# Mix block: the q and u projections move to the paired 512-column products, and the attention and gating steps beside them are re-timed

A Trainium2 kernel in Tile, reviewed for correctness before it was run.

## The reference

~~~python
import math
import jax, jax.numpy as jnp
from jax import lax
import numpy as np
D_MODEL = 1024
BATCH = 1
SEQ = 256
DEPTH = 2
D_FF = 2816
HEAD_DIM = 64
N_Q_HEADS = 16
N_KV_HEADS = 2
Q_PER_KV = N_Q_HEADS // N_KV_HEADS
ATTN_WIDTH = N_Q_HEADS * HEAD_DIM
KV_WIDTH = N_KV_HEADS * HEAD_DIM
WINDOW = 128
ATTN_BLOCK = 128
SGU_CHUNK = 128
SGU_GROUPS = 8
SGU_GROUP_CH = 128
SGU_WIDTH = SGU_GROUPS * SGU_GROUP_CH
IN_SPLIT_SIZES = (ATTN_WIDTH, KV_WIDTH, KV_WIDTH, SGU_WIDTH, SGU_WIDTH, D_MODEL, D_MODEL)
IN_WIDTH = sum(IN_SPLIT_SIZES)
IN_SPLIT_POINTS = tuple(int(p) for p in np.cumsum(IN_SPLIT_SIZES)[:-1])
RMS_EPS = 1e-6
LN_EPS = 1e-5
MASK_VALUE = -1e30
kernel_name = "hybrid_swa_sink_gmlp_macaron_sandwich"
def rms_norm(x, g):
    x32 = x.astype(jnp.float32)
    y = x32 * lax.rsqrt(jnp.mean(x32 * x32, axis=-1, keepdims=True) + RMS_EPS)
    return (y * g.astype(jnp.float32)).astype(x.dtype)
def layer_norm(x, g, b):
    x32 = x.astype(jnp.float32)
    mu = jnp.mean(x32, axis=-1, keepdims=True)
    xc = x32 - mu
    y = xc * lax.rsqrt(jnp.mean(xc * xc, axis=-1, keepdims=True) + LN_EPS)
    return (y * g.astype(jnp.float32) + b.astype(jnp.float32)).astype(x.dtype)
def swiglu(x, w1, w2):
    g, u = jnp.split(x @ w1, 2, axis=-1)
    return (jax.nn.silu(g) * u) @ w2
def sliding_window_attention(q, k, v, sinks):
    B, S, _ = q.shape
    nb = S // ATTN_BLOCK
    qb = q.reshape(B, nb, ATTN_BLOCK, N_KV_HEADS, Q_PER_KV, HEAD_DIM).astype(jnp.float32)
    kb = k.reshape(B, nb, ATTN_BLOCK, N_KV_HEADS, HEAD_DIM)
    vb = v.reshape(B, nb, ATTN_BLOCK, N_KV_HEADS, HEAD_DIM)
    kpad = jnp.zeros_like(kb[:, :1])
    vpad = jnp.zeros_like(vb[:, :1])
    k2 = jnp.concatenate([jnp.concatenate([kpad, kb[:, :-1]], axis=1), kb], axis=2).astype(jnp.float32)
    v2 = jnp.concatenate([jnp.concatenate([vpad, vb[:, :-1]], axis=1), vb], axis=2).astype(jnp.float32)
    scale = 1.0 / math.sqrt(HEAD_DIM)
    scores = jnp.einsum('bnqgrd,bnkgd->bngrqk', qb, k2) * scale
    qi = jnp.arange(ATTN_BLOCK)[:, None]
    kj = jnp.arange(2 * ATTN_BLOCK)[None, :]
    rel = qi + ATTN_BLOCK - kj
    band = (rel >= 0) & (rel < WINDOW)
    blk = jnp.arange(nb)[:, None, None]
    valid = band[None] & ((blk > 0) | (kj[None] >= ATTN_BLOCK))
    scores = jnp.where(valid[None, :, None, None], scores, MASK_VALUE)
    sink = sinks.astype(jnp.float32).reshape(1, 1, N_KV_HEADS, Q_PER_KV, 1)
    m = jnp.maximum(scores.max(axis=-1), sink)
    p = jnp.exp(scores - m[..., None])
    probs = p / (p.sum(axis=-1) + jnp.exp(sink - m))[..., None]
    out = jnp.einsum('bngrqk,bnkgd->bnqgrd', probs, v2)
    return out.reshape(B, S, ATTN_WIDTH).astype(q.dtype)
def spatial_gating(u, v, ln_g, ln_b, w_s, b_s):
    B, S, _ = u.shape
    nc = S // SGU_CHUNK
    vn = layer_norm(v, ln_g, ln_b).reshape(B, nc, SGU_CHUNK, SGU_GROUPS, SGU_GROUP_CH)
    causal = jnp.tril(jnp.ones((SGU_CHUNK, SGU_CHUNK), dtype=bool))
    w = jnp.where(causal[None], w_s, jnp.zeros_like(w_s))
    s = jnp.einsum('gts,bnsgc->bntgc', w, vn) + b_s.T[None, None, :, :, None]
    return u * s.reshape(B, S, SGU_WIDTH)
def setup_inputs(seed: int = 0) -> dict:
    key = jax.random.key(seed)
    ks = iter(jax.random.split(key, 32))
    f32 = jnp.float32
    def nrm(shape, fan_in, scale=1.0):
        return jax.random.normal(next(ks), shape, f32) * (scale * fan_in ** -0.5)
    def gain(shape):
        return 1.0 + 0.05 * jax.random.normal(next(ks), shape, f32)
    L, D = DEPTH, D_MODEL
    return {
        "x": jax.random.normal(next(ks), (BATCH, SEQ, D), f32),
        "ffn1_pre_g": gain((L, D)),
        "ffn1_w1": nrm((L, D, 2 * D_FF), D),
        "ffn1_w2": nrm((L, D_FF, D), D_FF),
        "ffn1_post_g": gain((L, D)),
        "mix_pre_g": gain((L, D)),
        "w_in": nrm((L, D, IN_WIDTH), D),
        "attn_sinks": 0.5 * jax.random.normal(next(ks), (L, N_Q_HEADS), f32),
        "sgu_ln_g": gain((L, SGU_WIDTH)),
        "sgu_ln_b": 0.02 * jax.random.normal(next(ks), (L, SGU_WIDTH), f32),
        "sgu_w": nrm((L, SGU_GROUPS, SGU_CHUNK, SGU_CHUNK), SGU_CHUNK, 0.5),
        "sgu_b": gain((L, SGU_GROUPS, SGU_CHUNK)),
        "w_attn_branch": nrm((L, ATTN_WIDTH, D), ATTN_WIDTH),
        "w_sgu_branch": nrm((L, SGU_WIDTH, D), SGU_WIDTH),
        "w_out": nrm((L, D, D), D),
        "mix_post_g": gain((L, D)),
        "ffn2_pre_g": gain((L, D)),
        "ffn2_w1": nrm((L, D, 2 * D_FF), D),
        "ffn2_w2": nrm((L, D_FF, D), D_FF),
        "ffn2_post_g": gain((L, D)),
    }
def reference(x, ffn1_pre_g, ffn1_w1, ffn1_w2, ffn1_post_g, mix_pre_g, w_in, attn_sinks,
              sgu_ln_g, sgu_ln_b, sgu_w, sgu_b, w_attn_branch, w_sgu_branch, w_out, mix_post_g,
              ffn2_pre_g, ffn2_w1, ffn2_w2, ffn2_post_g):
    for l in range(DEPTH):
        h = rms_norm(x, ffn1_pre_g[l])
        x = x + 0.5 * rms_norm(swiglu(h, ffn1_w1[l], ffn1_w2[l]), ffn1_post_g[l])
        h = rms_norm(x, mix_pre_g[l])
        z = h @ w_in[l]
        q, k, v, u_s, v_s, g_a, g_b = jnp.split(z, IN_SPLIT_POINTS, axis=-1)
        y_attn = sliding_window_attention(q, k, v, attn_sinks[l])
        y_sgu = spatial_gating(jax.nn.gelu(u_s, approximate=False), jax.nn.gelu(v_s, approximate=False),
                               sgu_ln_g[l], sgu_ln_b[l], sgu_w[l], sgu_b[l])
        merged = (jax.nn.sigmoid(g_a) * (y_attn @ w_attn_branch[l])
                  + jax.nn.sigmoid(g_b) * (y_sgu @ w_sgu_branch[l]))
        x = x + rms_norm(merged @ w_out[l], mix_post_g[l])
        h = rms_norm(x, ffn2_pre_g[l])
        x = x + 0.5 * rms_norm(swiglu(h, ffn2_w1[l], ffn2_w2[l]), ffn2_post_g[l])
    return x
_drawn_inputs = setup_inputs
def setup_inputs(seed=0):
    import zlib
    import numpy as np
    out = dict(_drawn_inputs(seed))
    spreads = {}
    factors = {'attn_sinks': 4.665, 'sgu_ln_g': 3.855, 'sgu_ln_b': 8.0}
    for name, (base, spread) in spreads.items():
        noise = np.random.default_rng([zlib.crc32(name.encode()), seed]).standard_normal(out[name].shape)
        drawn = base * np.exp(spread * noise) if base else spread * noise
        out[name] = __import__('jax').numpy.asarray(drawn.astype(out[name].dtype))
    for name, factor in factors.items():
        out[name] = (out[name] * factor).astype(out[name].dtype)
    return out
~~~

## The kernel before

This version passed the check below.

Parts that the change does not touch are left out, as marked.

~~~python
from contextlib import ExitStack
import concourse.bass as bass
import concourse.tile as tile
from concourse import mybir
from concourse._compat import with_exitstack
from concourse.masks import make_identity
F32 = mybir.dt.float32
F32R = mybir.dt.float32r
I32 = mybir.dt.int32
AF = mybir.ActivationFunctionType
ALU = mybir.AluOpType
PSUM = bass.MemoryType.PSUM
P = 128
D = 1024
KD = D // P
S = 256
NT = S // P
F = 2816
FC = F // P
FA = 4
DEPTH = 2
NH = 16
NKV = 2
HD = 64
G = 8
RMS_EPS = 1e-6
LN_EPS = 1e-5
MASK = -1e30
RING = 9
RAW = 4
STAG = 4
AHEAD = 7
HOLD = 4
LEAD = (9, 7, 5, 2)
LEAD_MIX = (6, 5, 4, 3)
AMONG = {1: "m8", 3: "n8"}
TURN = 1
TURN1 = 1
WARM = (11, 6)
ATTEND = (14, 20, 26, 32, 38, 44, 50, 56)
GELU = 1
GATING = 1
GATE = (31, 33)
@with_exitstack
def trunk(ctx: ExitStack, tc: tile.TileContext, a: dict, out: bass.AP):
    nc = tc.nc
    def pool(name, bufs, **kw):
        return ctx.enter_context(tc.tile_pool(name=name, bufs=bufs, **kw))
    const = pool("const", 1)
    rawp = pool("raw", RAW)
    ring = pool("ring", RING)
    xtp = pool("xt", 1)
    m8 = pool("m8", 6)
    n8 = pool("n8", 2)
    t4 = pool("t4", 2)
    t2 = pool("t2", 6)
    kvp = pool("kv", 1)
    gp = pool("gp", 2)
    lay = pool("lay", 1)
    tiny = pool("tiny", 4)
    tiny2 = pool("tiny2", 2)
    mm = pool("mm", 8, space=PSUM)
    ctx.enter_context(tc.manual_schedule())
    ids = [0]
    def new(p, shape, tag, dt=F32, **kw):
        ids[0] += 1
        return p.tile(shape, dt, tag=tag, name=f"{tag}_{ids[0]}", **kw)
    def f(ap):
        return ap.bitcast(F32)
    def flat(ap):
        return ap.rearrange("p a b -> p (a b)")
    class Stream:
        def __init__(self):
# ... lines 74 to 77 left out
            self.rest = None
            self.slip = False
            self.gain = {}
        def add(self, src, where="ring"):
# ... lines 82 to 90 left out
        def first(self):
            self.raw[0] = new(rawp, [P, 1024], "raw")
            both = new(m8, [P, 2, 1024], "m8", F32R)
            self.split[0] = both[:, 0, :], both[:, 1, :]
            self.loaded = self.ready = 1
            for b in halves():
                nc.sync.dma_start(self.raw[0][:, b], self.src[0][:, b])
                yield
            for i in range(2):
                self.high(0, (i,))
                yield
                self.lower(0, (i,))
                yield
            del self.raw[0]
            self.load(1 + RAW)
        def high(self, u, which=(0, 1)):
            h = self.split[u][0]
            if u not in self.gain:
                nc.scalar.copy(h, self.raw[u])
                return
            for i in which:
# ... lines 112 to 122 left out
        def upto(self, n, spare=0):
            while self.ready < min(n, len(self.src)):
# ... lines 125 to 130 left out
                if self.where[u] == "ring":
                    h, lo = new(ring, [P, 1024], "wh", F32R), new(ring, [P, 1024], "wl", F32R)
                else:
                    at = self.where[u]
                    both = new({"m8": m8, "n8": n8}[at], [P, 2, 1024], at, F32R)
                    h, lo = both[:, 0, :], both[:, 1, :]
                self.split[u] = (h, lo)
                self.high(u)
# ... lines 139 to 150 left out
        def __getitem__(self, u):
# ... lines 152 to 154 left out
            return self.split[u]
        def done(self, u):
            self.free += self.where[u] == "ring"
    st = Stream()
    def split(h, lo, src):
        nc.scalar.copy(h, src)
        nc.vector.tensor_tensor(out=lo, in0=src, in1=f(h), op=ALU.subtract)
    def halves():
        return [slice(h * 512, (h + 1) * 512) for h in range(2)]
    def square(parts, h, src):
        junk = new(t2, [P, 512], "t2")
        nc.scalar.activation(junk, src, AF.Square, accum_out=parts[:, h:h + 1])
    def rsqrt(sums):
        ys, ws = [], []
        for v, k in sums:
            y = new(tiny, [P, 1], "ry")
            nc.vector.tensor_scalar(out=y.bitcast(I32), in0=v.bitcast(I32), scalar1=-0.5,
                                    scalar2=float(0x5F3759DF + (k << 23)), op0=ALU.mult, op1=ALU.add)
            ys.append(y)
        for v, k in sums:
            w = new(tiny, [P, 1], "rw")
            nc.vector.tensor_scalar(out=w, in0=v, scalar1=-0.5 / 4.0 ** k, scalar2=None, op0=ALU.mult)
            ws.append(w)
        for _ in range(3):
            ts = []
            for y, w in zip(ys, ws):
                t = new(tiny, [P, 1], "rt")
                nc.vector.scalar_tensor_tensor(out=t, in0=y, scalar=w, in1=y, op0=ALU.mult, op1=ALU.mult)
                ts.append(t)
            for i, t in enumerate(ts):
                y = new(tiny, [P, 1], "ry")
                nc.vector.scalar_tensor_tensor(out=y, in0=t, scalar=1.5, in1=ys[i], op0=ALU.add, op1=ALU.mult)
                ys[i] = y
        return ys
    def total(parts):
# ... lines 190 to 192 left out
        return v
    def bank():
        return new(mm, [P, 512], "mm")
    def transpose4(src, c0):
        ps = bank().rearrange("p (a b) -> p a b", a=4)
        for k in range(4):
            nc.tensor.transpose(ps[:, k, :], src[:, (c0 + k) * P:(c0 + k + 1) * P], ident)
        return ps
    def rows_of(t):
        return slice(t * P, (t + 1) * P)
    def gain(name, l):
        g = new(gp, [P, D], "gain")
        nc.sync.dma_start(g, a[name][l:l + 1, :].partition_broadcast(P))
        return g
    def diagonal(rs):
        n = len(rs)
        dg = new(t2, [P, n, P], "t2")
        for i, r in enumerate(rs):
            nc.vector.tensor_scalar(out=dg[:, i, :], in0=ident, scalar1=r, scalar2=None, op0=ALU.mult)
        return dg
    def spread(dg):
        n = dg.shape[1]
        ps = bank()[:, 0:n * P]
        nc.tensor.matmul(ps, ones, flat(dg), start=True, stop=True)
        rb = new(t2, [P, n, P], "t2")
        nc.scalar.copy(flat(rb), ps)
        return rb
    def bc4(ap):
        return ap.unsqueeze(1).to_broadcast([P, 4, P])
    def passes(o, sh, sl, wh, wl, which, start, stop):
        every = ((sh, wh), (sh, wl), (sl, wh))
        for i in which:
            nc.tensor.matmul(o, every[i][0], every[i][1], start=start and i == 0, stop=stop and i == 2)
    def feature_major(o, u, ah, al):
        wh, wl = st[u]
        for k in range(KD):
            ks = slice(k * P, (k + 1) * P)
            nc.tensor.matmul(o, wh[:, ks], ah[:, k, :], start=(k == 0), stop=False)
            nc.tensor.matmul(o, wh[:, ks], al[:, k, :], start=False, stop=False)
            nc.tensor.matmul(o, wl[:, ks], ah[:, k, :], start=False, stop=(k == KD - 1))
        st.done(u)
    def row_major(o, u, m, ah, al):
        wh, wl = st[u]
        for t in range(NT):
            for i in range(2):
                k, ws = 2 * m + i, slice(i * 512, (i + 1) * 512)
                passes(o[t], ah[:, k, rows_of(t)], al[:, k, rows_of(t)], wh[:, ws], wl[:, ws], (0, 1, 2),
                       k == 0, k == KD - 1)
        st.done(u)
    def feature_pairs(os, us, both):
        wide = [[(o, st[u][0], flat(both[:, k]), k) for k in range(KD)] for o, u in zip(os, us)]
        narrow = [(o[:, 0:S], st[u][1], both[:, k, 0, :], k) for o, u in zip(os, us) for k in range(KD)]
        todo = [x for w in wide for x in w[:-1]] + narrow + [w[-1] for w in wide]
        for out_, w, x, k in todo:
            nc.tensor.matmul(out_, w[:, k * P:(k + 1) * P], x, start=(k == 0 and x.shape[1] == 2 * S),
                             stop=(k == KD - 1 and x.shape[1] == 2 * S))
        for u in us:
            st.done(u)
    class FirstFFN:
        def __init__(self, l, i, early=()):
            self.units = list(early)
            for u in range(len(early), 8):
                self.units.append(st.add(a[f"ffn{i}_w1"][l, u], "m8" if u < HOLD else "ring"))
            self.o = [None, None]
        def begin(self, t):
            self.o[t] = [bank(), bank()]
        def steps(self, t, xth, xtl):
            def one(half, k, which=(0, 1, 2)):
                h, lo = st[self.units[half * 4 + k // 2]]
                ws = slice(k % 2 * 512, (k % 2 + 1) * 512)
                passes(self.o[t][half], xth[:, k, rows_of(t)], xtl[:, k, rows_of(t)], h[:, ws], lo[:, ws],
                       which, k == 0, k == KD - 1)
                if t == 1 and k % 2 and 2 in which:
                    st.done(self.units[half * 4 + k // 2])
            hi = [lambda k=k: one(0, k, (0, 1)) for k in range(4)]
            lo = [lambda k=k: one(0, k, (2,)) for k in range(4)]
            rest = [lambda h=h, k=k: one(h, k, (0, 1, 2)) for h in range(2) for k in range(4 * (1 - h), KD)]
            def both():
                one(0, 5, (0, 1))
                for k in (4, 5):
                    one(0, k, (2,))
            rest[0:2] = [lambda: one(0, 4, (0, 1)), both]
            return hi, lo, rest, one
        late = 11
        turn0 = 10
        def finish(self, t, r, hts):
            o = self.o[t]
            s = new(t2, [P, 512], "t2")
            hh = new(t2, [P, 512], "t2")
            if r is None:
                nc.scalar.activation(s, o[0], AF.Silu)
# ... lines 284 to 290 left out
    class FirstMix:
# ... lines 292 to 295 left out
        def begin(self, t):
            self.o[t] = [bank(), bank()]
        def steps(self, t, xth, xtl):
            def one(k, which):
                h, lo = st[self.units[k]]
                for i in which:
                    for o, b in zip(self.o[t], halves()):
                        passes(o, xth[:, k, rows_of(t)], xtl[:, k, rows_of(t)], h[:, b], lo[:, b],
                               (i,), k == 0, k == KD - 1)
                if t == 1 and 2 in which:
                    st.done(self.units[k])
            def two(k):
                if k == 0:
                    self.kv[t] = bank()
                h, lo = st[self.units[8 + k // 4]]
                ws = slice(k % 4 * 256, (k % 4 + 1) * 256)
                passes(self.kv[t][:, 0:256], xth[:, k, rows_of(t)], xtl[:, k, rows_of(t)], h[:, ws], lo[:, ws],
                       (0, 1, 2), k == 0, k == KD - 1)
                if t == 1 and k % 4 == 3:
                    st.done(self.units[8 + k // 4])
            hi = [lambda k=k: one(k, (0, 1)) for k in range(4)]
            lo = [lambda k=k: one(k, (2,)) for k in range(4)]
            rest = [lambda k=k: one(k, (0, 1, 2)) for k in range(4, KD)] + [lambda k=k: two(k) for k in range(KD)]
            return hi, lo, rest
        late = 6
        turn0 = 2
        def finish(self, t, r, kv):
            vs, vv, kth, ktl, lng, lnb = kv
            sc = 1.0 if r is None else r
            o2 = self.kv[t]
            kd = new(t2, [P, NKV, 2, HD], "t2")
            ksrc = o2[:, P:2 * P].rearrange("p (g d) -> p g d", g=NKV)
            for i in range(2):
                nc.vector.tensor_scalar(out=kd[:, :, i, :], in0=ksrc, scalar1=sc, scalar2=None, op0=ALU.mult)
            for o, b in zip(self.o[t], halves()):
                nc.scalar.activation(vs[:, t, b], o, AF.Gelu, scale=sc)
            vsrc = o2[:, 0:P].rearrange("p (g d) -> p g d", g=NKV)
# ... lines 333 to 335 left out
            def turn():
                kp = bank()[:, 0:NKV * P].rearrange("p (a b) -> p a b", a=NKV)
                for g in range(NKV):
                    nc.tensor.transpose(kp[:, g, :], kd[:, g, :, :].rearrange("p r d -> p (r d)"), ident)
                nc.scalar.copy(kth[:, :, rows_of(t)], kp)
                sums = new(tiny2, [P, 2, 6], "st")
                for h in range(2):
                    nc.vector.bn_stats(sums[:, h, :], vs[:, t, h * 512:(h + 1) * 512])
                yield 1
                for r in range(2):
                    b = slice(r * HD, (r + 1) * HD)
                    nc.vector.tensor_tensor(out=ktl[r][b, :, rows_of(t)], in0=kp[b], in1=f(kth[b, :, rows_of(t)]),
                                            op=ALU.subtract)
                mv = new(tiny2, [P, 2], "mv")
                nc.vector.bn_aggr(mv, sums.rearrange("p a b -> p (a b)"))
                ve = new(tiny, [P, 1], "rv")
                nc.vector.tensor_scalar(out=ve, in0=mv[:, 1:2], scalar1=LN_EPS, scalar2=None, op0=ALU.add)
                rs, = rsqrt([(ve, 0)])
                yield 1
                nc.vector.scalar_tensor_tensor(out=vs[:, t, :], in0=vs[:, t, :], scalar=mv[:, 0:1], in1=lng,
                                               op0=ALU.subtract, op1=ALU.mult)
                yield 1
                nc.vector.scalar_tensor_tensor(out=vs[:, t, :], in0=vs[:, t, :], scalar=rs, in1=lnb,
                                               op0=ALU.mult, op1=ALU.add)
            return turn
    def project(units, lhs, k_post, gpost, gpre, nxt, xt, behind=None):
        n = len(units)
        n0 = n - STAG
        o = [[bank(), bank()] for _ in range(NT)]
        def one(t, c, h, b):
            lh, ll = lhs(c)
            wh, wl = st[units[c]]
            passes(o[t][h], lh[:, rows_of(t)], ll[:, rows_of(t)], wh[:, b], wl[:, b], (0, 1, 2), c == 0, c == n - 1)
        end = units[-1] + 1
        fence = end if nxt is None else nxt.first.units[-1] + 1
        lead = LEAD if n > KD else LEAD_MIX
        for c in range(n0):
            if behind:
                behind(c, 0)
            for t in range(NT):
                for h, b in enumerate(halves()):
                    one(t, c, h, b)
            st.done(units[c])
            if behind:
                behind(c, 1)
# ... lines 381 to 400 left out
        def head(t, between=None):
            for h in range(2):
                for c in range(n0, n):
                    if h == 1 and c == n - TURN and between:
                        between()
                    one(t, c, h, halves()[h])
                    if t == h == 1:
                        st.done(units[c])
                measure(t, h)
                if h == 0:
                    weigh_o(t, 0)
        if nxt is None:
# ... lines 413 to 416 left out
            r, = rsqrt([(total(parts[0]), k_post)])
            for h, b in enumerate(halves()):
                add(0, h, r)
                nc.sync.dma_start(out[rows_of(0), b], xs[0][:, b])
# ... lines 421 to 445 left out
            return None
        xth, xtl = xt
        first = nxt.first
        def turn(t, h):
# ... lines 450 to 452 left out
        def high(t, h, ps, pieces=1):
            n = 4 // pieces
            for k in range(0, 4, n):
                nc.scalar.copy(xth[:, h * 4 + k:h * 4 + k + n, rows_of(t)], ps[:, k:k + n, :])
        def low(t, h, ps):
            at = (slice(None), slice(h * 4, h * 4 + 4), rows_of(t))
            nc.vector.tensor_tensor(out=xtl[at], in0=ps, in1=f(xth[at]), op=ALU.subtract)
        head(0)
        r, = rsqrt([(total(parts[0]), k_post)])
# ... lines 462 to 472 left out
        first.begin(0)
        hi, lo, rest = first.steps(0, xth, xtl)[:3]
        for i, s in enumerate(hi):
            if i == TURN1:
                ps[1] = turn(0, 1)
# ... lines 478 to 483 left out
        nsq = [new(tiny2, [P, 2], "nsq") for _ in range(NT)]
        for h, b in enumerate(halves()):
            square(nsq[0], h, xs[0][:, b])
        add(1, 0, r1)
# ... lines 488 to 497 left out
        st.low()
        for i, s in enumerate(rest):
            if i == first.late:
                turned = [turn(1, h) for h in range(2)]
# ... lines 502 to 510 left out
        first.begin(1)
        hi, lo, rest = first.steps(1, xth, xtl)[:3]
        for i, s in enumerate(hi + lo):
            s()
            if i % 2 == 0:
                st.upto(min(st.ready + 1, first.units[-1] + 1 + AHEAD))
        for i, s in enumerate(rest):
            if i == 0:
                for h in range(2):
# ... lines 520 to 524 left out
            s()
            if i % 2:
                st.upto(min(st.ready + 1, first.units[-1] + 1 + AHEAD))
        return first.finish(1, None, nxt.into)
    class FFN:
        def __init__(self, l, i, early=()):
            self.l, self.i = l, i
            w1, w2 = a[f"ffn{i}_w1"][l], a[f"ffn{i}_w2"][l]
            self.first = FirstFFN(l, i, early)
            n = 2 * (FC - FA)
            self.cols = [st.add(w1[8 + u]) for u in range(n)]
            self.rows = [st.add(w2[u]) for u in range(FC)]
            self.into = None
            self.pre, self.post, self.k_post = f"ffn{i}_pre_g", f"ffn{i}_post_g", 4
        def prepare(self):
            self.into = [(new(m8, [P, 8, S], "m8", F32R), new(m8, [P, 8, S], "m8", F32R))]
        def lhs(self, c):
            return self.into[c // 8][0][:, c % 8, :], self.into[c // 8][1][:, c % 8, :]
        def middle(self, xt, xth, xtl, turn1, early):
            for _ in range(2):
                self.into.append((new(m8, [P, 8, S], "m8", F32R), new(m8, [P, 8, S], "m8", F32R)))
            for c in range(FA, FC):
                o = [bank(), bank()]
                us = self.cols[(c - FA) * 2:(c - FA) * 2 + 2]
                feature_pairs(o, us, xt)
                if c == FA + 2:
                    turn1()
                s = new(t2, [P, 512], "t2")
                y = s.rearrange("p (a b) -> p a b", a=2)
                for half in range(2):
                    nc.scalar.copy(y[:, half, :], o[half][:, S:2 * S])
                    nc.vector.tensor_tensor(out=y[:, half, :], in0=o[half][:, 0:S], in1=y[:, half, :], op=ALU.add)
                    if half == 0:
                        nc.scalar.activation(y[:, 0, :], y[:, 0, :], AF.Silu)
                nc.vector.tensor_tensor(out=y[:, 1, :], in0=y[:, 0, :], in1=y[:, 1, :], op=ALU.mult)
                st.upto(us[1] + 1 + AHEAD)
                hh, hl = self.lhs(c)
                split(hh, hl, s[:, S:2 * S])
                if c == FA + 2:
                    early()
    class Mix:
        def __init__(self, l):
            self.l = l
            w = a["w_in"][l]
            self.first = FirstMix(l)
            self.q = [st.add(w[10 + j]) for j in range(KD)]
            self.u = [st.add(w[18 + j]) for j in range(KD)]
            self.gb = [st.add(w[34 + j]) for j in range(KD)]
            self.sg = [st.add(a["w_sgu_branch"][l, j]) for j in range(KD)]
            self.ga = [st.add(w[26 + j]) for j in range(KD)]
            self.at = [st.add(a["w_attn_branch"][l, j]) for j in range(KD)]
            self.rows, self.among = [], []
            for j in range(KD):
# ... lines 578 to 596 left out
        def gating(self, g):
            vs = self.into[0]
            ps = bank().rearrange("p (a b c) -> p a b c", a=2, b=NT)
            for i in range(2):
                for n in range(NT):
                    nc.tensor.matmul(ps[:, i, n, :], vs[:, n, (g + i) * P:(g + i + 1) * P], self.wt[:, g + i, :],
                                     start=True, stop=True)
            yield 1
            y = new(t2, [P, 2, NT, P], "t2")
            nc.vector.tensor_tensor(out=y, in0=ps, in1=self.sb[:, g:g + 2, :].unsqueeze(2).to_broadcast([P, 2, NT, P]),
                                    op=ALU.add)
            yf = y.rearrange("p a n t -> p a (n t)")
            nc.vector.tensor_tensor(out=yf, in0=yf, in1=self.ut[:, g:g + 2, :], op=ALU.mult)
            yield 1
            nc.scalar.copy(self.ysh[:, g:g + 2, :], yf)
            yield 1
            nc.vector.tensor_tensor(out=self.ysl[:, g:g + 2, :], in0=yf, in1=f(self.ysh[:, g:g + 2, :]),
                                    op=ALU.subtract)
        def attend(self, g, n, heads):
# ... lines 616 to 619 left out
            qs = rows_of(n)
            s = [bank().rearrange("p (a b) -> p a b", a=2) for _ in range(2)]
            for i in range(2):
                for r in range(2):
                    q_ = qs_[r][:, heads[0] // 2 + i, qs]
                    if n == 0:
                        nc.tensor.matmul(s[r][:, i, :], q_, keys[:, r:r + 2, g, 0:nk], start=True, stop=True)
                    else:
                        nc.tensor.matmul(s[r][:, i, :], q_, kth[:, g, 0:nk], start=True, stop=False)
                        nc.tensor.matmul(s[r][:, i, :], q_, ktl[r][:, g, 0:nk], start=False, stop=True)
            yield 3
            m = new(tiny2, [P, 4], "m")
            p = new(t4, [P, 4, nk + 1], "t4")
            if n == 0:
                for r in range(2):
                    nc.vector.tensor_tensor(out=p[:, 2 * r:2 * r + 2, 0:nk], in0=s[r][:, :, 0:nk],
                                            in1=mask[:, 1:2, :].to_broadcast([P, 2, P]), op=ALU.add)
            for i, hd in enumerate(order):
                part = s[i // 2][:, i % 2, :]
                nc.vector.tensor_tensor_reduce(out=p[:, i, 0:nk], in0=part[:, P:2 * P] if n == 0 else part,
                                               in1=p[:, i, 0:nk] if n == 0 else mask.rearrange("p a b -> p (a b)"),
                                               scale=1.0, scalar=sinks[:, l, hd:hd + 1], op0=ALU.add, op1=ALU.max,
                                               accum_out=m[:, i:i + 1])
            nm = new(tiny2, [P, 4], "nm")
            nc.vector.tensor_scalar(out=nm, in0=m, scalar1=-1.0, scalar2=None, op0=ALU.mult)
            nc.scalar.copy(p[:, :, nk:nk + 1].rearrange("p (r j) a -> p r (j a)", r=2),
                           sinks[:, l, heads[0]:heads[0] + 4].rearrange("p (j r) -> p r j", r=2))
            yield 1
            sm = new(tiny2, [P, 4], "sm")
            for i in range(4):
                nc.scalar.activation(p[:, i, :], p[:, i, :], AF.Exp, bias=nm[:, i:i + 1],
                                     accum_out=sm[:, i:i + 1])
            yield 3
            rd = new(tiny2, [P, 4], "rd")
            nc.vector.reciprocal(rd, sm)
            nc.vector.tensor_tensor(out=p[:, :, 0:nk], in0=p[:, :, 0:nk],
                                    in1=rd.unsqueeze(2).to_broadcast([P, 4, nk]), op=ALU.mult)
            yield 4
            parts = []
            for c in range(n + 1):
                ps = bank()
                for i in range(4):
                    nc.tensor.transpose(ps[:, i * P:(i + 1) * P], p[:, i, c * P:(c + 1) * P], ident)
                ph, pl = new(t2, [P, 512], "t2", F32R), new(t2, [P, 512], "t2", F32R)
                split(ph, pl, ps)
                parts.append((c, ph, pl))
            yield 5
            o = bank()
            for c, ph, pl in parts:
                v = vv[:, c, g].rearrange("p r d -> p (r d)")
                nc.tensor.matmul(o, v, ph, start=(c == 0), stop=False)
                nc.tensor.matmul(o, v, pl, start=False, stop=(c == n))
            o = o.rearrange("p (a b) -> p a b", a=4)
            yield 2
            y0, y = [new(t2, [P, 2, P], "t2") for _ in range(2)]
            sides = [(slice(r * HD, (r + 1) * HD), slice((1 - r) * HD, (2 - r) * HD), o[:, 2 * r:2 * r + 2, :])
                     for r in range(2)]
            for own, other, o in sides:
                nc.scalar.copy(y0[own], o[other])
            yield 1
            for own, other, o in sides:
                nc.vector.tensor_tensor(out=y[own], in0=o[own], in1=y0[own], op=ALU.add)
            yield 1
            js = slice(heads[0] // 2, heads[0] // 2 + 2)
            nc.scalar.copy(yah[:, js, qs], y)
            yield 1
            nc.vector.tensor_tensor(out=yal[:, js, qs], in0=y, in1=f(yah[:, js, qs]), op=ALU.subtract)
        def middle(self, xt, xth, xtl, turn1, early):
            todo = {}
            now = [0]
            def at(slot, fn):
                todo.setdefault(slot, []).append(fn)
            def go(gen, half):
                wait = next(gen, None)
                if wait is not None:
                    at(divmod(half + wait, 2), lambda: go(gen, half + wait))
            def beside(product):
                for fn in todo.pop((now[0], 0), ()):
                    fn()
                u = product()
                for fn in todo.pop((now[0], 1), ()):
                    fn()
                if u in self.at:
                    st.upto(self.rows[-1] + 1, 1)
                else:
                    st.upto(u + 1 + AHEAD)
                now[0] += 1
            def pairs(units, ah, al, evac):
                for j in range(KD):
                    def product():
                        if j % 2 == 0:
                            o[:] = [bank().rearrange("p (a b) -> p a b", a=2)]
                        feature_major(o[0][:, j % 2, :], units[j], ah, al)
                        return units[j]
                    if j % 2 == 0:
                        o = [None]
                    beside(product)
                    if j % 2:
                        half = 2 * now[0] + 1
                        at(divmod(half, 2), lambda j=j, o=o[0], half=half: go(evac(j - 1, o), half))
            def quads(units, ah, al, evac):
                for j in range(KD):
                    def product():
                        if j % 4 == 0:
                            o[:] = [bank() for _ in range(NT)]
                        row_major(o, units[j], j % 4, ah, al)
                        return units[j]
                    if j % 4 == 0:
                        o = [None] * NT
                    beside(product)
                    if j % 4 == 3:
                        for t in range(NT):
                            half = 2 * now[0] + t
                            at(divmod(half, 2), lambda h=j // 4, t=t, o=o[t], half=half: go(evac(h, t, o), half))
            self.ut = new(n8, [P, G, S], "n8")
            at((3, 0), lambda: go(turn1(), 6))
            at((20, 0), early)
            self.ysh, self.ysl = new(m8, [P, G, S], "m8", F32R), new(m8, [P, G, S], "m8", F32R)
            self.qs = new(m8, [P, KD, S], "m8", F32R), new(m8, [P, KD, S], "m8", F32R)
            self.yah, self.yal = new(m8, [P, KD, S], "m8", F32R), new(m8, [P, KD, S], "m8", F32R)
            def evac_q(j, o):
                js = slice(j, j + 2)
                own = [(self.qs[r], slice(r * HD, (r + 1) * HD), slice((1 - r) * HD, (2 - r) * HD)) for r in range(2)]
                for q, b, _ in own:
                    nc.scalar.mul(q[b, js, :], o[b], 0.125)
                yield 1
                for q, b, other in own:
                    nc.vector.scalar_tensor_tensor(out=q[other, js, :], in0=o[b], scalar=0.125,
                                                   in1=f(q[b, js, :]), op0=ALU.mult, op1=ALU.subtract)
            calls = [(g, n, list(range(h, h + 4))) for g in range(NKV) for n in range(NT)
                     for h in range(g * 8, g * 8 + 8, 4)]
            for half, call in zip(ATTEND, calls):
                at(divmod(half, 2), lambda half=half, call=call: go(self.attend(*call), half))
            pairs(self.q, xth, xtl, evac_q)
            def evac_u(j, o):
                nc.scalar.copy(self.ut[:, j:j + 2, :], o)
                if j % 4 == 2:
                    us = slice(j - 2, j + 2)
                    yield GELU
                    nc.scalar.activation(self.ut[:, us, :], self.ut[:, us, :], AF.Gelu)
                    for g in (j - 2, j):
                        yield GATING
                        yield from self.gating(g)
            pairs(self.u, xth, xtl, evac_u)
            def rows_to(dst, h, t, o):
                nc.scalar.copy(dst[:, t, halves()[h]], o)
                yield from ()
            rows_ = {}
            def place(name):
                if name not in rows_:
                    rows_[name] = new(n8, [P, NT, D], "n8")
                return rows_[name]
            quads(self.gb, xth, xtl, lambda h, t, o: rows_to(place("gb"), h, t, o))
            def gate_b(h):
                b, gb, so = halves()[h], place("gb"), place("so")
                nc.scalar.activation(gb[:, :, b], gb[:, :, b], AF.Sigmoid)
                yield 2
                for t in range(NT):
                    nc.gpsimd.tensor_tensor(out=so[:, t, b], in0=so[:, t, b], in1=gb[:, t, b], op=ALU.mult)
            for h, slot in enumerate(GATE):
                at((slot, 0), lambda h=h, slot=slot: go(gate_b(h), 2 * slot))
            quads(self.sg, self.ysh, self.ysl, lambda h, t, o: rows_to(place("so"), h, t, o))
            ga = new(m8, [P, NT, D], "m8")
            def gate_a(h, t, o):
                nc.scalar.activation(ga[:, t, halves()[h]], o, AF.Sigmoid)
                yield from ()
            quads(self.ga, xth, xtl, gate_a)
            self.mh, self.ml = new(m8, [P, KD, S], "m8", F32R), new(m8, [P, KD, S], "m8", F32R)
            def merge(h, t, o):
                b = halves()[h]
                y = new(t2, [P, 512], "t2")
                nc.vector.tensor_tensor(out=y, in0=o, in1=ga[:, t, b], op=ALU.mult)
                nc.gpsimd.tensor_tensor(out=y, in0=y, in1=place("so")[:, t, b], op=ALU.add)
                yield 4
                at_ = (slice(None), slice(h * 4, h * 4 + 4), rows_of(t))
                ps = transpose4(y, 0)
                nc.scalar.copy(self.mh[at_], ps)
                yield 1
                nc.vector.tensor_tensor(out=self.ml[at_], in0=ps, in1=f(self.mh[at_]), op=ALU.subtract)
            quads(self.at, self.yah, self.yal, merge)
            def behind(c, part):
                for fn in todo.pop((now[0] + c, part), ()):
                    fn()
            return behind
    subs = []
# ... lines 805 to 841 left out
    def quarter0(t, h):
        return slice(None), slice(h * 4, h * 4 + 4), rows_of(t)
    def high0(x, t, h, src):
        nc.scalar.copy(x[0][quarter0(t, h)], src)
    def low0(x, t, h, src):
        nc.vector.tensor_tensor(out=x[1][quarter0(t, h)], in0=src, in1=f(x[0][quarter0(t, h)]), op=ALU.subtract)
# ... lines 848 to 854 left out
    SOON, LATE = ((0, 0), (0, 2), (1, 0)), ((0, 1), (1, 1), (1, 2))
# ... lines 856 to 859 left out
    def warm(n):
        for _ in range(n):
            nc.tensor.transpose(cold[:, 0:P], ident, ident)
    cold = bank()
    table = new(tiny, [P, 1], "rt")
    nc.scalar.activation(table, ident[:, 0:1], AF.Copy)
# ... lines 866 to 922 left out
    units(5)
    both = new(xtp, [P, KD, 2, S], "xt", F32R)
    xt = both[:, :, 0, :], both[:, :, 1, :]
    def norm(t, h):
        if h == 0:
# ... lines 928 to 930 left out
        else:
            nc.vector.tensor_tensor(out=xg[t][:, 4:8, :], in0=xg[t][:, 4:8, :], in1=bc4(rb[:, t, :]), op=ALU.mult)
        high0(xt, t, h, xg[t][:, h * 4:h * 4 + 4, :])
    def normed(t, h):
        low0(xt, t, h, xg[t][:, h * 4:h * 4 + 4, :])
    norm(0, 0)
    norm(0, 1)
# ... lines 938 to 950 left out
    def turn1():
        for turn in turns:
            turn()
    for i, sub in enumerate(subs):
        last = i == len(subs) - 1
        nxt = None if last else subs[i + 1]
# ... lines 957 to 967 left out
def kernel(**inputs):
# ... lines 969 to 971 left out
    L = DEPTH
# ... lines 973 to 1008 left out
    args = {n[3:]: nc.dram_tensor(n, x.shape, F32, kind="ExternalInput").ap() for n, x in arrays.items()}
    out = nc.dram_tensor("out", (S, D), F32, kind="ExternalOutput").ap()
# ... lines 1011 to 1015 left out
~~~

## The change

The q and u projections of the mixing block used three 256-column matmuls per 128-row chunk. They now take the form the feed-forward block already uses: the high weight half multiplies the high and low activations side by side in one 512-column matmul, and only the low weight half needs a separate 256-column one. Each pair of units gets two PSUM banks, and a small generator `sums` adds the two column halves before the q split and the u evacuation. Because banks and scratch tiles live longer, the start slots in `ATTEND`, the `GATING` gap and two waits inside `attend` are shifted to spread the load.

~~~diff
--- before.py
+++ after.py
@@ -36,11 +36,11 @@
 AMONG = {1: "m8", 3: "n8"}
 TURN = 1
 TURN1 = 1
 WARM = (11, 6)
-ATTEND = (14, 20, 26, 32, 38, 44, 50, 56)
+ATTEND = (17, 23, 29, 35, 44, 52, 58, 66)
 GELU = 1
-GATING = 1
+GATING = 2
 GATE = (31, 33)
 @with_exitstack
 def trunk(ctx: ExitStack, tc: tile.TileContext, a: dict, out: bass.AP):
     nc = tc.nc
@@ -222,31 +222,27 @@
     def passes(o, sh, sl, wh, wl, which, start, stop):
         every = ((sh, wh), (sh, wl), (sl, wh))
         for i in which:
             nc.tensor.matmul(o, every[i][0], every[i][1], start=start and i == 0, stop=stop and i == 2)
-    def feature_major(o, u, ah, al):
-        wh, wl = st[u]
-        for k in range(KD):
-            ks = slice(k * P, (k + 1) * P)
-            nc.tensor.matmul(o, wh[:, ks], ah[:, k, :], start=(k == 0), stop=False)
-            nc.tensor.matmul(o, wh[:, ks], al[:, k, :], start=False, stop=False)
-            nc.tensor.matmul(o, wl[:, ks], ah[:, k, :], start=False, stop=(k == KD - 1))
-        st.done(u)
     def row_major(o, u, m, ah, al):
         wh, wl = st[u]
         for t in range(NT):
             for i in range(2):
                 k, ws = 2 * m + i, slice(i * 512, (i + 1) * 512)
                 passes(o[t], ah[:, k, rows_of(t)], al[:, k, rows_of(t)], wh[:, ws], wl[:, ws], (0, 1, 2),
                        k == 0, k == KD - 1)
         st.done(u)
-    def feature_pairs(os, us, both):
-        wide = [[(o, st[u][0], flat(both[:, k]), k) for k in range(KD)] for o, u in zip(os, us)]
-        narrow = [(o[:, 0:S], st[u][1], both[:, k, 0, :], k) for o, u in zip(os, us) for k in range(KD)]
+    def pair_products(os, us, chunk):
+        wide = [[(o, st[u][0], flat(chunk(k)), k) for k in range(KD)] for o, u in zip(os, us)]
+        narrow = [(o[:, 0:S], st[u][1], chunk(k)[:, 0, :], k) for o, u in zip(os, us) for k in range(KD)]
         todo = [x for w in wide for x in w[:-1]] + narrow + [w[-1] for w in wide]
-        for out_, w, x, k in todo:
-            nc.tensor.matmul(out_, w[:, k * P:(k + 1) * P], x, start=(k == 0 and x.shape[1] == 2 * S),
-                             stop=(k == KD - 1 and x.shape[1] == 2 * S))
+        def product(out_, w, x, k):
+            whole = x.shape[1] == 2 * S
+            nc.tensor.matmul(out_, w[:, k * P:(k + 1) * P], x, start=k == 0 and whole, stop=k == KD - 1 and whole)
+        return [lambda x=x: product(*x) for x in todo]
+    def feature_pairs(os, us, chunk):
+        for fn in pair_products(os, us, chunk):
+            fn()
         for u in us:
             st.done(u)
     class FirstFFN:
         def __init__(self, l, i, early=()):
@@ -545,9 +541,9 @@
                 self.into.append((new(m8, [P, 8, S], "m8", F32R), new(m8, [P, 8, S], "m8", F32R)))
             for c in range(FA, FC):
                 o = [bank(), bank()]
                 us = self.cols[(c - FA) * 2:(c - FA) * 2 + 2]
-                feature_pairs(o, us, xt)
+                feature_pairs(o, us, lambda k: xt[:, k])
                 if c == FA + 2:
                     turn1()
                 s = new(t2, [P, 512], "t2")
                 y = s.rearrange("p (a b) -> p a b", a=2)
@@ -648,9 +644,9 @@
             sm = new(tiny2, [P, 4], "sm")
             for i in range(4):
                 nc.scalar.activation(p[:, i, :], p[:, i, :], AF.Exp, bias=nm[:, i:i + 1],
                                      accum_out=sm[:, i:i + 1])
-            yield 3
+            yield 2
             rd = new(tiny2, [P, 4], "rd")
             nc.vector.reciprocal(rd, sm)
             nc.vector.tensor_tensor(out=p[:, :, 0:nk], in0=p[:, :, 0:nk],
                                     in1=rd.unsqueeze(2).to_broadcast([P, 4, nk]), op=ALU.mult)
@@ -662,9 +658,9 @@
                     nc.tensor.transpose(ps[:, i * P:(i + 1) * P], p[:, i, c * P:(c + 1) * P], ident)
                 ph, pl = new(t2, [P, 512], "t2", F32R), new(t2, [P, 512], "t2", F32R)
                 split(ph, pl, ps)
                 parts.append((c, ph, pl))
-            yield 5
+            yield 6
             o = bank()
             for c, ph, pl in parts:
                 v = vv[:, c, g].rearrange("p r d -> p (r d)")
                 nc.tensor.matmul(o, v, ph, start=(c == 0), stop=False)
@@ -703,21 +699,32 @@
                     st.upto(self.rows[-1] + 1, 1)
                 else:
                     st.upto(u + 1 + AHEAD)
                 now[0] += 1
-            def pairs(units, ah, al, evac):
-                for j in range(KD):
-                    def product():
-                        if j % 2 == 0:
-                            o[:] = [bank().rearrange("p (a b) -> p a b", a=2)]
-                        feature_major(o[0][:, j % 2, :], units[j], ah, al)
-                        return units[j]
-                    if j % 2 == 0:
-                        o = [None]
-                    beside(product)
-                    if j % 2:
-                        half = 2 * now[0] + 1
-                        at(divmod(half, 2), lambda j=j, o=o[0], half=half: go(evac(j - 1, o), half))
+            def wide_pairs(units, evac):
+                for j in range(0, KD, 2):
+                    o = [bank() for _ in range(2)]
+                    todo_ = pair_products(o, units[j:j + 2], lambda k: xt[:, k])
+                    for i, part in enumerate((todo_[:12], todo_[12:])):
+                        def product():
+                            for fn in part:
+                                fn()
+                            if i:
+                                for u in units[j:j + 2]:
+                                    st.done(u)
+                            return units[j + i]
+                        beside(product)
+                    half = 2 * now[0] + 1
+                    at(divmod(half, 2), lambda j=j, o=o, half=half: go(evac(j, o), half))
+            def sums(o):
+                y = new(t2, [P, 2, S], "t2")
+                for i in range(2):
+                    nc.scalar.copy(y[:, i, :], o[i][:, S:2 * S])
+                yield 1
+                for i in range(2):
+                    nc.vector.tensor_tensor(out=y[:, i, :], in0=o[i][:, 0:S], in1=y[:, i, :], op=ALU.add)
+                yield 1
+                return y
             def quads(units, ah, al, evac):
                 for j in range(KD):
                     def product():
                         if j % 4 == 0:
@@ -739,29 +746,31 @@
             self.yah, self.yal = new(m8, [P, KD, S], "m8", F32R), new(m8, [P, KD, S], "m8", F32R)
             def evac_q(j, o):
                 js = slice(j, j + 2)
                 own = [(self.qs[r], slice(r * HD, (r + 1) * HD), slice((1 - r) * HD, (2 - r) * HD)) for r in range(2)]
+                y = yield from sums(o)
                 for q, b, _ in own:
-                    nc.scalar.mul(q[b, js, :], o[b], 0.125)
+                    nc.scalar.mul(q[b, js, :], y[b], 0.125)
                 yield 1
                 for q, b, other in own:
-                    nc.vector.scalar_tensor_tensor(out=q[other, js, :], in0=o[b], scalar=0.125,
+                    nc.vector.scalar_tensor_tensor(out=q[other, js, :], in0=y[b], scalar=0.125,
                                                    in1=f(q[b, js, :]), op0=ALU.mult, op1=ALU.subtract)
             calls = [(g, n, list(range(h, h + 4))) for g in range(NKV) for n in range(NT)
                      for h in range(g * 8, g * 8 + 8, 4)]
             for half, call in zip(ATTEND, calls):
                 at(divmod(half, 2), lambda half=half, call=call: go(self.attend(*call), half))
-            pairs(self.q, xth, xtl, evac_q)
+            wide_pairs(self.q, evac_q)
             def evac_u(j, o):
-                nc.scalar.copy(self.ut[:, j:j + 2, :], o)
+                y = yield from sums(o)
+                nc.scalar.copy(self.ut[:, j:j + 2, :], y)
                 if j % 4 == 2:
                     us = slice(j - 2, j + 2)
                     yield GELU
                     nc.scalar.activation(self.ut[:, us, :], self.ut[:, us, :], AF.Gelu)
                     for g in (j - 2, j):
                         yield GATING
                         yield from self.gating(g)
-            pairs(self.u, xth, xtl, evac_u)
+            wide_pairs(self.u, evac_u)
             def rows_to(dst, h, t, o):
                 nc.scalar.copy(dst[:, t, halves()[h]], o)
                 yield from ()
             rows_ = {}
~~~

## The check

The check is the build for the chip, then a run in the instruction-level simulator with its race detector on. The run must end, and the outputs must be finite and agree with the reference within bounds. The ways it can end:

A. it passes
B. a data race: two accesses to the same memory (SBUF, PSUM or DRAM) that nothing orders, a PSUM bank conflict among them
C. a semaphore race: a wait that different increments can meet, or an increment or clear that is not ordered with a wait and can change what the wait sees
D. deadlock or hang: instructions wait on each other for ever, whether the build finds the cycle, the simulator stops, or the run times out
E. NaN or inf turns up in an output or on the way
F. wrong values: finite, but they differ from the reference by more than the check allows
G. a read of memory that was never written or still holds another tile's data, or an access out of bounds
H. the build refuses the kernel: no space, an operand or instruction that the hardware rules do not allow, or a check of the builder such as low-precision accumulation
I. the chip stops the program with an error

## The review, before the run

**Products.** `pair_products` yields 14 wide, 16 narrow and 2 closing wide matmuls. The 12/20 cut gives 6144 moving columns to each slot. The k=0 wide matmul has `start` and covers all 512 columns. The Trainium skill's PSUM page says such a start clears the written bits of the whole bank, and the narrow ones then accumulate into columns 0:256. The sum is wh·xh + wl·xh + wh·xl, as before. The `product` closure is called at once by `beside`, so late binding is harmless.

**Weight ring.** Both units of a pair are held until the second slot. After the first slot, `st.upto(u + 1 + AHEAD)` keeps at most 8 units against `RING = 9`. Safe.

**q split.** `y[b]` and `q[b, js, :]` start on the same partition, so the two SBUF inputs of the Vector op agree. Shapes are [64, 2, 256]. Safe.

**PSUM banks.** Pair m holds two banks from slot 2m until half 4m+6. Adding scores, transposes, the attention output, gating and the quads, the worst counts are 7 (about halves 30, 45 and 68) of 8.

**t2 (6 slots).** At half 39, `attend` call 1 reads its two tiles before call 2 takes four, and gating takes one: 5. At halves 41, 42, 44, 48, 71 and 77 the count reaches exactly 6. t4 never exceeds 2.

**m8 and n8.** The six m8 tiles are as before, and q is released at half 66, before the later tiles need slots. `gb` is first written at half 40, while `ut` is now read until 44 and `vs` until 43. If `vs` also sits in n8, whose allocation is not shown, ScalarE would wait there. TensorE can still reach the gating matmul of half 43 without later ScalarE work, so this looks like a stall rather than a cycle.

**Gating against the sgu branch.** The last `ysl` write is at half 46, and `self.sg` starts at slot 24 (half 48). Safe.

**Attention against its branch product: the least trusted place.** Offsets from the start h are scores 0, max 3, exp 4, normalise 6, transposes 10, PV 16, y0 18, y 19, `yah` 20, `yal` 21. The changes 3→2 and 5→6 cancel, so the length stays 21.

Slots are q 0–7, u 8–15, gb 16–23, sg 24–31, ga 32–39 and at 40–47. The old last start, 56, ended at half 77, before slot 40.

The new last start is 66, for `calls[7]`: g=1, n=1, heads 12–15. Its `js` is 6:8 and its `qs` is rows 128:256. `yah` is written at half 86 = (43, 0), before that slot's product. `yal` is written at half 87 = (43, 1), and `beside` runs that list after `product()`.

The product of slot 43 is `row_major(o, units[3], 3, ah, al)`, with `k = 2 * m + i` = 6, 7 and both t. Its third pass takes `al[:, k, rows_of(t)]`, which for t=1 is exactly `yal[:, 6:8, 128:256]`.

The read is therefore emitted before the only write of those bytes. Dependency tracking follows code order, so it makes the write wait for the read rather than the reverse. The m8 slot was used by earlier feed-forward tiles and held weights, so those bytes still belong to an earlier tile and the simulator refuses the read.

A start of 65 would put `yal` at (43, 0) and just fit. Call 6 (start 58) ends at half 79 and is fine.

Chances: A 7%, B 2%, C 1%, D 10%, E 4%, F 5%, G 68%, H 2%, I 1%.
Forecast: G

## The result

The version read memory that it had not written, or went out of bounds.

~~~text
RuntimeError: Attempt to read data for sbuf tensor m8_456_2295 (id: 397) accessed memory that's potentially conflicting with
  - m8_328_1784 (line 67, id: 281)
~~~

## The repair

A later version passed the same check. Against the failing version:

~~~diff
--- before.py
+++ after.py
@@ -31,19 +31,19 @@
 STAG = 4
 AHEAD = 7
 HOLD = 4
 LEAD = (9, 7, 5, 2)
 LEAD_MIX = (6, 5, 4, 3)
 AMONG = {1: "m8", 3: "n8"}
 TURN = 1
 TURN1 = 1
 WARM = (11, 6)
-ATTEND = (17, 23, 29, 35, 44, 52, 58, 66)
+ATTEND = (17, 23, 29, 35, 41, 47, 54, 60)
 GELU = 1
 GATING = 2
 GATE = (31, 33)
 @with_exitstack
 def trunk(ctx: ExitStack, tc: tile.TileContext, a: dict, out: bass.AP):
     nc = tc.nc
     def pool(name, bufs, **kw):
         return ctx.enter_context(tc.tile_pool(name=name, bufs=bufs, **kw))
     const = pool("const", 1)
@@ -666,22 +666,22 @@
                 nc.tensor.matmul(o, v, ph, start=(c == 0), stop=False)
                 nc.tensor.matmul(o, v, pl, start=False, stop=(c == n))
             o = o.rearrange("p (a b) -> p a b", a=4)
             yield 2
             y0, y = [new(t2, [P, 2, P], "t2") for _ in range(2)]
             sides = [(slice(r * HD, (r + 1) * HD), slice((1 - r) * HD, (2 - r) * HD), o[:, 2 * r:2 * r + 2, :])
                      for r in range(2)]
             for own, other, o in sides:
                 nc.scalar.copy(y0[own], o[other])
-            yield 1
+            yield 2
             for own, other, o in sides:
                 nc.vector.tensor_tensor(out=y[own], in0=o[own], in1=y0[own], op=ALU.add)
-            yield 1
+            yield 2
             js = slice(heads[0] // 2, heads[0] // 2 + 2)
             nc.scalar.copy(yah[:, js, qs], y)
             yield 1
             nc.vector.tensor_tensor(out=yal[:, js, qs], in0=y, in1=f(yah[:, js, qs]), op=ALU.subtract)
         def middle(self, xt, xth, xtl, turn1, early):
             todo = {}
             now = [0]
             def at(slot, fn):
                 todo.setdefault(slot, []).append(fn)
~~~

## Which parts matter

Each of these was run through the same check:

- only the part of the repair at lines 40 to 40 (from `ATTEND = (17, 23, 29, 35, 44, 52, 58, 66)`) of the failing version: passed the check
- only the part of the repair at lines 675 to 678 (from `yield 1`) of the failing version: read memory that it had not written, or went out of bounds, as before

## Why

The fault is the last start in `ATTEND = (17, 23, 29, 35, 44, 52, 58, 66)`. It finishes the last attention call after the product that consumes its result.

`go` resumes a generator at its current half plus the value it yielded. In the failing version `attend` yields 3, 1, 2, 4, 6, 2, 1, 1, 1, which sum to 21. The `yah` copy therefore falls 20 halves after the start, and the `yal` subtraction falls 21 halves after it. The edits `yield 3` to `yield 2` and `yield 5` to `yield 6` leave this total unchanged.

The eighth call is g=1, n=1 with heads 12 to 15. It writes `js` = 6:8 and `qs` = rows 128:256. Starting at 66, it writes `yah` at half 86, which is (43, 0), and `yal` at half 87, which is (43, 1). In `beside`, the part-1 list runs after `u = product()`.

Six groups of eight products fill slots 0 to 47: q, u, gb, sg, ga, at. The attention branch starts at slot 40. Its product in slot 43 is `row_major` with m=3, so `k, ws = 2 * m + i, ...` gives k = 6 and 7. For t=1 the first two passes read `ah`, already written at (43, 0). The third pass reads `al[:, k, rows_of(t)]`, which is `yal[:, 6:8, 128:256]`. In code order that read precedes the only write of those bytes in this tile.

Earlier calls had written other parts of `yal`, so the tile already held its m8 slot. The untouched part still belonged to an earlier m8 tile. The simulator refused the read: "accessed memory that's potentially conflicting with" an older m8 tile. The order follows the code, so the semaphores that Tile derives from it could not have helped. A tracked dependency would only make the later write wait for the earlier read.

Before the change the last start was 56, and `yal` landed at half 77, before slot 40.

The new `ATTEND` line is the cure, and it passed alone. With start 60 and 21 halves, `yal` is written at half 81, which is (40, 1). The write now stands before the slot 43 read in the code, so the read depends on it. That removes the fault and does not merely silence the check.

The two `yield 2` edits between `y0`, `y` and `yah` do not contribute. They lengthen the call to 23 halves. Alone, with start 66, they move `yah` to (44, 0) and `yal` to (44, 1), later still, and that version failed in the same class. Together with start 60 they give half 83, (41, 1), which is still in time.

The repair also lowers three other starts: 44, 52 and 58. In the failing version those calls write `yal` at halves 65, 73 and 79, all before slot 40, so this deadline did not need them. Changing 66 to 65 alone would put `yal` at (43, 0), just before the product (not run).

The message does not name `yal`, and every tile made by `new` shares one source line. Matching tile `m8_456_2295` to `yal` therefore rests on the arithmetic and on the two partial runs.

## On a chip

By the code, yes: the third-pass matmuls of slot 43 would multiply whatever the earlier m8 tile left in those bytes. That would corrupt the first 512 columns of the attention branch for tokens 128 to 255, and nothing in the code shown would report it, while slot 47 would read the right values for the other columns. No chip run is shown.

## The review in hindsight

The review found the fault and the letter. The deciding step was counting the last call to half 87, turning it into (43, 1), and noting that `beside` runs that list after `product()`. It then matched `js` 6:8 and rows 128:256 against `k = 2 * m + i` with m=3.

It also checked that the two waits edited inside `attend` cancel, which left the start value as the cause. The partial run of the `ATTEND` line alone agrees with this, though it lowers four starts together.

One statement went partly beyond the evidence: that the slot "was used by earlier feed-forward tiles and held weights". The six `into` tiles of a feed-forward block fill the six m8 slots, so the first half holds. The message shows that an older m8 tile had owned the bytes, not that it held weights. The forecast did not depend on it.

## What to carry to other kernels

When work is interleaved by hand-set slot numbers, re-timing one entry moves every later step of that generator. Add up all its waits and compare each write with the first product that reads those bytes, including whether the callback runs before or after the product within the slot.

Dependency tracking that follows code order cannot rescue a read written ahead of its producer. When a tile is filled piece by piece, check every piece, the last one included, because earlier pieces give the tile its slot and can leave the rest holding another tile's bytes.
